# A change to a kernel

A Trainium2 kernel in Tile. Each change is traced through the code before it is run; then its result is given, and at the end why.

## The inputs

From the reference program:

~~~python
D_MODEL = 1024
BATCH = 1
SEQ = 1024
DEPTH = 1
DEC_BATCH = 8
DEC_SEQ = 8
PAST_LEN = 2048
PAGE_SIZE = 128
FOX_HEADS = 8
FOX_HEAD_DIM = 64
GLA_HEADS = 4
GLA_KEY_DIM = 64
GLA_VAL_DIM = 128
GLA_GATE_RANK = 16
GLA_GATE_TAU = 16.0
GLA_CHUNK = 64
Q_BLOCK = 128
FFN_DIM = 2752
NORM_EPS = 1e-6
PROJ_SIZES = (
    FOX_HEADS * FOX_HEAD_DIM,
    FOX_HEADS * FOX_HEAD_DIM,
    FOX_HEADS * FOX_HEAD_DIM,
    FOX_HEADS,
    GLA_HEADS * GLA_KEY_DIM,
    GLA_HEADS * GLA_KEY_DIM,
    GLA_HEADS * GLA_VAL_DIM,
    GLA_HEADS * GLA_VAL_DIM,
    GLA_GATE_RANK,
)
PROJ_WIDTH = sum(PROJ_SIZES)
MIX_WIDTH = FOX_HEADS * FOX_HEAD_DIM + GLA_HEADS * GLA_VAL_DIM
kernel_name = 'fox_gla_parallel_heads_macaron_step'
~~~

The reference program's inputs, by name, type and shape:

~~~text
x_prompt: float32 [1, 1024, 1024]
x_sample: float32 [8, 8, 1024]
cache_k: float32 [1, 160, 128, 8, 64]
cache_v: float32 [1, 160, 128, 8, 64]
cache_logf: float32 [1, 160, 128, 8]
state_gla: float32 [1, 8, 4, 64, 128]
page_table: int32 [8, 16]
ffn1_norm_pre: float32 [1, 1024]
ffn1_w_gu: float32 [1, 1024, 5504]
ffn1_w_down: float32 [1, 2752, 1024]
ffn1_norm_post: float32 [1, 1024]
mix_norm_pre: float32 [1, 1024]
w_in: float32 [1, 1024, 3096]
b_forget: float32 [1, 8]
w_gate_up: float32 [1, 16, 256]
b_gate: float32 [1, 256]
gla_norm: float32 [1, 128]
w_out: float32 [1, 1024, 1024]
mix_norm_post: float32 [1, 1024]
ffn2_norm_pre: float32 [1, 1024]
ffn2_w_gu: float32 [1, 1024, 5504]
ffn2_w_down: float32 [1, 2752, 1024]
ffn2_norm_post: float32 [1, 1024]
~~~

## The kernel

This version passes the check below. Parts that the changes do not touch are left out, as marked.

~~~python
from contextlib import ExitStack
import numpy as np
import concourse.bass as bass
import concourse.tile as tile
from concourse import mybir
from concourse.masks import make_identity
F32 = mybir.dt.float32
F32R = mybir.dt.float32r
I32 = mybir.dt.int32
U8 = mybir.dt.uint8
AF = mybir.ActivationFunctionType
ALU = mybir.AluOpType
AX = mybir.AxisListType
PSUM = bass.MemoryType.PSUM
DRAM = bass.MemoryType.DRAM
P = 128
D = 1024
KB = 8
TP = 1024
TS = 64
T = TP + TS
# ... lines 22 to 27 stand in the diff
GROUPS1 = [[0, 1, 2, 3], [4, 5, 6, 7], [8, 9, 10, 11], [12, 13, 14, 15], [16, 17, 18, 19], [20, 21]]
EPS = 1e-6
NW = 3
NRAWW = 2
NSUMS = 3
NCW = 320
NMM = 3
# ... lines 35 to 42 left out
def run(g):
    for _ in g:
        pass
def together(*gens):
    live = list(gens)
    while live:
# ... lines 49 to 53 left out
class Sums:
    def __init__(self, gate, up, f, first=None):
        self.gate, self.up, self.f = gate, up, f
        self.i = 0 if first is None else first.count
        self.first = first or self
        self.first.count = self.i + 1
    def load(self, s):
        if self.first is self:
            nc = s.nc
            h = KB * P // 2
            lo, hi = slice(0, h), slice(h, 2 * h)
# ... lines 65 to 79 left out
class Feed:
    def __init__(self, step, reqs):
        self.step, self.reqs = step, reqs
        self.raws, self.parts = [], []
        self.taken = self.freed = 0
        self.ahead = NW
    def _raw(self):
# ... lines 87 to 92 left out
        pieces, _ = req
# ... lines 94 to 99 left out
    def _split(self):
# ... lines 101 to 107 left out
        if place is None:
            hi = s.W.tile([P, KB * P], F32R, name=s.uid("wh"), tag="whi", bufs=NW)
            lo = s.W.tile([P, KB * P], F32R, name=s.uid("wl"), tag="wlo", bufs=NW)
        else:
            hi, lo = place()
        s.split(hi[:, :n], lo[:, :n], t[:, :n])
        self.parts.append((hi, lo))
    def pump(self, ahead=None):
        ahead = ahead or self.ahead
        while len(self.parts) < min(len(self.reqs), self.freed + ahead):
            self._split()
        while len(self.raws) < min(len(self.reqs), len(self.parts) + NRAWW):
            self._raw()
        while len(self.raws) < min(len(self.reqs), len(self.parts) + NSUMS) and isinstance(self.reqs[len(self.raws)], Sums):
            self._raw()
    def get(self):
        while len(self.parts) <= self.taken:
            self._split()
        self.taken += 1
        return self.parts[self.taken - 1]
# ... lines 128 to 130 left out
class Part:
    def __init__(self, **kw):
        self.__dict__.update(kw)
    room = rb = end = None
    raw = early = False
    between = {}
class Step:
    def __init__(self, ctx, tc, A, O):
        self.ctx, self.tc, self.nc, self.A, self.O = ctx, tc, tc.nc, A, O
        nc = self.nc
        self.const = ctx.enter_context(tc.tile_pool(name="const", bufs=1))
        self.dram = ctx.enter_context(tc.tile_pool(name="dram", bufs=1, space=DRAM))
        self.n = 0
        self.side, self.quick, self.bg, self.pend = [], [], [], []
        self.ncw, self.ssb, self.xb = NCW, 3, 2
        self.ready = set()
        self.kept, self.later = False, []
# ... lines 148 to 153 stand in the diff
        self.ident = cp.tile([P, P], F32, name="ident")
        make_identity(nc, self.ident)
        self.ones = cp.tile([P, P], F32, name="ones")
        nc.vector.memset(self.ones, 1.0)
        self.mhalf = cp.tile([P, 4], F32, name="mhalf")
        nc.vector.memset(self.mhalf, -0.5)
        self.gain = cp.tile([P, 6, KB], F32, name="gain")
    def uid(self, s):
        self.n += 1
        return f"{s}_{self.n}"
    def split(self, hi, lo, src, noted=False):
        note = self.note if noted else lambda ins: ins
        for ins in (self.nc.scalar.copy(hi, src), self.nc.vector.tensor_tensor(out=lo, in0=src, in1=hi.bitcast(F32), op=ALU.subtract)):
            self.keep(ins)
            note(ins)
    def keep(self, ins):
        if self.kept:
            self.tc.keep_in_program_order(ins)
            self.note(ins)
# ... lines 173 to 178 stand in the diff
        pend, self.pend = self.pend, []
        for fn in pend:
            fn()
    def tick(self, us):
        self.flush()
        self.now += us
        self.step_side()
        self.due += us * self.rate
        while self.due >= 1:
            self.due -= 1
            self.piece()
    def step_side(self, force=False):
        for q in list(self.quick) + self.side[:1]:
            if force or self.now >= q[1]:
                with ExitStack() as st:
                    for ins in self.last.values() if self.pin else ():
                        st.enter_context(self.tc.issue_after(ins))
                    d = next(q[0], self)
                if d is self:
                    (self.quick if q in self.quick else self.side).remove(q)
                else:
                    q[1] = self.now + (d or STEP)
    def beside(self, g, quick=False, begin=False):
        d = next(g, self) if begin else 0.0
        if d is not self:
            (self.quick if quick else self.side).append([g, self.now + (d or 0.0)])
# ... lines 205 to 207 left out
    def in_calm(self):
        while self.kept and not self.calm:
            yield 1.0
    def drain(self, quick=False):
        self.flush()
        while self.quick or (self.side and not quick):
            self.step_side(True)
    def at(self, c0):
        if self.plain:
            return (*self.plain, c0)
        return (*self.ua, c0) if c0 < HALF else (*self.ub, c0 - HALF)
    def mm(self, n):
        return self.pm.tile([P, 512], F32, name=self.uid("mm"), tag="mm", bufs=self.nmm)[:, :n]
    def bank(self, i, n):
        if i < self.nmm:
            return self.mm(n)
        return self.other(n)
    def other(self, n):
        return self.px.tile([P, 512], F32, name=self.uid("mx"), tag="mx", bufs=3)[:, :n]
    def gemm(self, w, c0, n, packed=False):
        nc = self.nc
        hi, lo = w
        xh, xl, o = self.at(c0)
        ps = self.mm(n)
        for k in range(KB):
            s = slice(k * P, k * P + P)
            ops = [(ps, hi[:, s], xh), (ps, hi[:, s], xl), (ps, lo[:, s], xh)]
            if packed:
# ... lines 236 to 242 stand in the diff
        nc = self.nc
        if k < 2:
            sums.append(pool.tile([P, self.ncw], F32, name=self.uid("ss"), tag=f"ss{k}", bufs=self.ssb))
        sq = sums[k] if k < 2 else pool.tile([P, self.ncw], F32, name=self.uid("sq"), tag="sq", bufs=2)
        nc.scalar.activation(out=sq[:, :n], in_=yk, func=AF.Square)
        if k >= 2:
            odd = k % 2 and k < KB - 1
            s = sums[odd][:, :n]
            (nc.gpsimd if odd else nc.vector).tensor_tensor(out=s, in0=s, in1=sq[:, :n], op=ALU.add)
        if k == KB - 2:
            nc.vector.tensor_tensor(out=sums[0][:, :n], in0=sums[0][:, :n], in1=sums[1][:, :n], op=ALU.add)
    def ptile(self, kind):
        tag, bufs = self.banks[kind]
        return self.ps.tile([P, 512], F32, name=self.uid("n" + kind), tag=tag, bufs=bufs)
    def rms(self, sums, n, pool, kind):
        nc = self.nc
        wn = windows(n)
        col = self.ptile(kind)[:, :8]
        for j, o in enumerate(wn):
            nc.tensor.matmul(col[:, 2 * j:2 * j + 2], sums[0][:, o:o + P], self.ones[:, :2], start=True, stop=True)
        return self.rms_col(col, len(wn), pool)
    def rms_col(self, col, m, pool):
# ... lines 265 to 267 left out
        nc.vector.tensor_scalar(vs, col.rearrange("p (j c) -> p j c", c=2)[:, :m, 0], 1.0 / D, EPS, op0=ALU.mult, op1=ALU.add)
        self.pow = nc.gpsimd.tensor_tensor(out=vs, in0=vs, in1=self.mhalf[:, :m], op=ALU.pow).ins
        return vs
    def stat(self, sums, n, pool, out):
        yield self.haste or DREDUCE
        out.append(self.rms(sums, n, pool, "col"))
    def rms_diag(self, vs, pool):
        m = vs.shape[-1]
        dg = pool.tile([P, (self.ncw + P - 1) // P, P], F32, name=self.uid("dg"), tag="dg", bufs=1)
        self.nc.vector.tensor_tensor(out=dg[:, :m], in0=self.ident.unsqueeze(1).to_broadcast([P, m, P]), in1=vs.unsqueeze(2).to_broadcast([P, m, P]), op=ALU.mult)
        return dg
    def rms_rows(self, dg, n):
        rb = self.ptile("rows")
        for j, o in enumerate(windows(n)):
            self.nc.tensor.matmul(rb[:, o:o + P], self.ones, dg[:, j], start=True, stop=True)
        return rb
    def need(self, key):
        while key not in self.ready:
            self.step_side(True)
    def norm(self, y, y0, c0, n, pool, post=None, pre=None, v=None, key=None):
        nc = self.nc
        rows = lambda k: y[:, k, c0 - y0:c0 - y0 + n]
        if v is None:
            sums = []
            for k in range(KB):
                self.square(rows(k), k, n, pool, sums)
            v = [self.rms(sums, n, pool, "col2")]
        if post:
            gi, res, out = post
            xs = []
            def fetch():
                k = 2 * len(xs)
                if k < KB:
                    xs.append(pool.tile([P, 2, self.ncw], F32, name=self.uid("x"), tag="x", bufs=self.xb))
                    nc.sync.dma_start(xs[-1][:, :, :n], res[:, k:k + 2, c0:c0 + n])
            for _ in range(self.xb):
                fetch()
        while not v:
            yield
        yield self.haste / 3 or 2.0
        dg = self.rms_diag(v[0], pool)
# ... lines 309 to 314 stand in the diff
                    yield
                nc.vector.scalar_tensor_tensor(out=rows(k), in0=rows(k), scalar=self.gain[:, gi, k:k + 1], in1=rb[:, :n], op0=ALU.mult, op1=ALU.mult)
                (nc.gpsimd if k % 2 else nc.vector).tensor_tensor(out=rows(k), in0=rows(k), in1=xs[k // 2][:, k % 2, :n], op=ALU.add)
                if k % 2:
                    fetch()
                if k % 4 == 3:
                    s = slice(k - 3, k + 1)
                    nc.sync.dma_start(out[:, s, c0:c0 + n], y[:, s, c0 - y0:c0 - y0 + n])
                if pre is not None:
                    self.square(rows(k), k, n, pool, sums)
            if pre is None:
                self.ready.add((key, c0))
                return
            yield DREDUCE
            v = self.rms(sums, n, pool, "col2")
            yield 1.0
            dg = self.rms_diag(v, pool)
            yield DROWS
        rb = self.rms_rows(dg, n)
        xh, xl, o = self.at(c0)
        for k in range(KB):
            if k and k % 2 == 0:
                yield
            yk = rows(k)
            nc.vector.scalar_tensor_tensor(out=yk, in0=yk, scalar=self.gain[:, pre, k:k + 1], in1=rb[:, :n], op0=ALU.mult, op1=ALU.mult)
            uh, ul = xh[:, k, o:o + n], xl[:, k, o:o + n]
# ... lines 341 to 346 stand in the diff
        tile = lambda: pool.tile([P, 2, self.ncw], F32, name=self.uid("x"), tag="x", bufs=self.xb)[:, :, :n]
        while not self.kept:
            yield 5.0
        self.pin = True
        yield 10.0 if c0 == 0 else 1.0
        sums = []
        for k in range(0, KB, 2):
# ... lines 354 to 357 left out
            for j in range(2):
                self.square(t[:, j], k + j, n, pool, sums)
# ... lines 360 to 362 left out
        v = self.rms(sums, n, pool, "col2")
        yield 3.0
        dg = self.rms_diag(v, pool)
        yield 3.0
        rb = self.rms_rows(dg, n)
        for k in range(0, KB, 2):
            t, x = tile(), tile()
            nc.sync.dma_start(t, raw[:, k:k + 2, c0:c0 + n])
            nc.sync.dma_start(x, res[:, k:k + 2, c0:c0 + n])
            yield 5.0
            yield from self.in_calm()
            for j in range(2):
                nc.vector.scalar_tensor_tensor(out=t[:, j], in0=t[:, j], scalar=self.gain[:, gi, k + j:k + j + 1], in1=rb[:, :n], op0=ALU.mult, op1=ALU.mult)
# ... lines 376 to 378 left out
    def ffn(self, w_gu, w_dn, f):
        nc = self.nc
        hid, sgs, sums = {}, {}, {}
# ... lines 382 to 386 left out
        def gated(t, src, x):
            if f.tanh:
                self.note(nc.scalar.activation(out=t, in_=src, func=AF.Tanh, scale=0.5))
# ... lines 390 to 396 left out
        def rooted(out, src, rb, eng=nc.vector):
            self.note(eng.tensor_tensor(out=out, in0=src, in1=rb, op=ALU.mult))
        def rows(o):
            return None if f.rb is None else f.rb[:, o]
        def release(c0, n, fn):
            held = [] if f.rb is None else [f.hold[c] for c in f.hold if c0 <= c < c0 + n and f.hold[c] is not None]
            held[-1].append(fn) if held else self.soon(fn)
        def sg(hb):
            sgs[hb] = f.H.tile([P, f.n], F32, name=self.uid("sg"), tag="sg", bufs=2)
        def gate(hb, w, c0, n):
            o = slice(c0 - f.b0, c0 - f.b0 + n)
            ps = self.gemm(w, c0, n)
            t, rb = sgs[hb][:, o], rows(o)
            def evac():
                if rb is not None:
                    rooted(t, ps, rb)
                gated(t, ps if rb is None else t, ps)
            release(c0, n, evac)
        def up(hb, w, c0, n):
            o = slice(c0 - f.b0, c0 - f.b0 + n)
            ps = self.gemm(w, c0, n)
            hh, hl = hid[hb]
            t, rb = sgs[hb][:, o], rows(o)
# ... lines 420 to 426 stand in the diff
            o = slice(c0 - f.b0, c0 - f.b0 + n)
            ps = self.gemm(w, c0, n)
            hh, hl = hid[HB_TAIL]
            t, rb = sgs[HB_TAIL][:, o], rows(o)
            def evac():
                x = None
                if f.tanh:
                    x = f.H.tile([P, NCW], F32, name=self.uid("gx"), tag="gx", bufs=1)[64:, :n]
                    nc.scalar.copy(x, ps[:64])
                if rb is not None:
                    rooted(t[64:], ps[:64], rb[:64])
                gated(t[64:], ps[:64] if rb is None else t[64:], x)
                times(t[:64], t[64:], ps[64:])
                if rb is not None:
                    rooted(t[:64], t[:64], rb[:64])
                nc.scalar.copy(hh[:64, o], t[:64])
                nc.scalar.copy(hh[64:, o], t[:64])
                nc.vector.tensor_tensor(out=hl[:64, o], in0=t[:64], in1=hh[:64, o].bitcast(F32), op=ALU.subtract)
                nc.gpsimd.tensor_copy(hl[64:, o], self.zero[64:, :1].to_broadcast([64, n]))
            release(c0, n, evac)
        def down(g, d2, w, wt, c0, n, first, s0=0, sums=None):
            downs(g, [(d2, w, wt, c0, n, s0, sums)], first)
        def downs(g, parts, first):
            pds = {}
            last = g[-1:] if len(g) > 1 else g
            for hbs in ((g[:-1], last) if len(g) > 1 else (g,)):
                for part in parts:
                    d2, w, wt, c0, n, s0, sums = part
                    hi, lo = w
                    o = slice(c0 - f.b0, c0 - f.b0 + n)
                    seq = []
                    for e in range(2):
                        for hb in hbs:
                            i = g.index(hb)
                            hh, hl = hid[hb]
                            s = slice(s0 + (2 * i + e) * P, s0 + (2 * i + e) * P + P)
                            x, xl = hh[:, o], hl[:, o]
                            if hb == HB_TAIL:
                                ops = [(wt[:, e * P:e * P + P], x), (hi[:, s], xl)]
                            else:
                                ops = [(hi[:, s], x), (hi[:, s], xl), (lo[:, s], x)]
                            seq.append(((d2, c0, e), i, ops))
                    for key, i, ops in seq:
# ... lines 470 to 476 stand in the diff
        def evac_down(pds, first, d2, w, wt, c0, n, s0, sums):
            if first and f.room:
                self.need(("sevens", f.b0))
            for e in range(2):
                k = 2 * d2 + e
                yk = f.y[:, k, c0 - f.y0:c0 - f.y0 + n]
                if first:
                    self.note(nc.scalar.copy(yk, pds[d2, c0, e]))
                else:
                    self.note(nc.vector.tensor_tensor(out=yk, in0=yk, in1=pds[d2, c0, e], op=ALU.add))
                if sums is not None and not f.raw:
                    self.square(yk, k, n, f.N, sums)
# ... lines 489 to 494 stand in the diff
                self.beside(f.after(c0, n, v))
        def job_first(g, ws):
            make(g)
            for hb in g:
                sg(hb)
            for i, (c0, n) in enumerate(f.firsts):
                f.first(i)
                if f.room and len(g) == 2 and i == len(f.firsts) - 1 and not f.early:
                    self.beside(sevens(), True)
                tail(ws[0], c0, n)
                if i == len(f.firsts) - 1:
                    self.feed.free(1, NW)
                gate(g[1], ws[1], c0, n)
                up(g[1], ws[2], c0, n)
        def job_gate(g, hb, w, chunks):
            if hb == g[0]:
                make(g)
            if f.room and hb == 2 and HB_TAIL in g and f.rb is None:
                self.beside(sevens(), True)
# ... lines 514 to 519 left out
        def seven(z, w, half, b, done):
            hi, lo = w
# ... lines 522 to 524 left out
            ps = self.mm(n) if z.turn or self.nmm > 3 else self.other(n)
            for k in range(KB // 2):
                s = slice((half * KB // 2 + k) * P, (half * KB // 2 + k + 1) * P)
                ops = [(hi[:, s], xh[:, k]), (hi[:, s], xl[:, k]), (lo[:, s], xh[:, k])]
                for j, (a, x) in enumerate(ops):
                    nc.tensor.matmul(ps, a, x, start=(k == 0 and j == 0), stop=(k == KB // 2 - 1 and j == len(ops) - 1))
                self.tick(len(ops) * n * COL)
# ... lines 532 to 538 left out
        def job_seven(g, hb, i, z, w):
# ... lines 540 to 555 left out
            whole, last = slice(0, 2 * n), hb == g[-1]
# ... lines 557 to 566 left out
            elif i == 2:
                def first(ps):
# ... lines 569 to 571 left out
                seven(z, w, 0, "b21", first)
                def second(ps):
                    add(up[:, a], z.v, ps)
                    if last:
# ... lines 576 to 578 left out
            else:
                def third(ps):
                    add(t[:, b], z.u, ps)
                    if last:
# ... lines 583 to 588 left out
        def sevens():
            n = f.n // 2
            y = f.y
            b11, b12, b21, b22 = [y[:, r, c] for r in (slice(0, 4), slice(4, 8)) for c in (slice(0, n), slice(n, 2 * n))]
            uh, ul, _ = self.at(f.b0)
            f.operands = dict(b11=(uh[:, :4, :n], ul[:, :4, :n]), b21=(uh[:, 4:, :n], ul[:, 4:, :n]), b22=(uh[:, 4:, n:], ul[:, 4:, n:]))
            f.operands.update(f.room())
            for nm, out, p, q in (("t1", b11, b12, b11), ("t3", b12, b22, b12), ("t2", b22, b22, b11), ("t4", b21, b21, b22)):
                for h in (slice(0, 2), slice(2, 4)):
                    with self.tc.issue_after(self.mark):
                        nc.vector.tensor_tensor(out=out[:, h], in0=p[:, h], in1=q[:, h], op=ALU.subtract)
                    yield 1.0
                    hi, lo = f.operands[nm]
                    with self.tc.issue_after(self.mark):
                        self.split(hi[:, h], lo[:, h], out[:, h])
                    yield 1.0
            self.ready.add(("sevens", f.b0))
        f.sevens = sevens
        def job_down(g, d2, w, chunks, final):
            wt = None
# ... lines 609 to 615 stand in the diff
                    s = sums.setdefault(c, [])
                down(g, d2, w, wt, *c, HB_TAIL in g, 0, s)
        def job_last(g, ws, cs):
            self.kept, self.pin, self.haste = False, False, 3.0
            make(g)
# ... lines 621 to 626 stand in the diff
                s = []
                for d2 in range(4):
                    down(g, d2, ws[4 + d2 // 2], None, *c, False, d2 % 2 * 4 * P, s)
        jobs = []
        for g, chunks, kind in f.plan:
            if kind == "jobs":
                jobs += chunks
                continue
            if kind == "first":
                jobs.append(([gu(0), gu(1), gu(2)], lambda *ws, g=g: job_first(g, ws), 1))
                for hb in g[2:]:
                    jobs.append(([gu(2 * hb - 1)], lambda w, g=g, hb=hb, c=chunks: job_gate(g, hb, w, c), 0))
                    jobs.append(([gu(2 * hb)], lambda w, hb=hb, c=chunks: job_up(hb, w, c), 0))
            elif kind == "last":
                up4 = [gu(2 * hb - 1 + i) for hb in g for i in range(2)]
                dn = [[w_dn[d2][:, 2 * P * g[0]:2 * P * (g[-1] + 1)] for d2 in d] for d in ((0, 1), (2, 3))]
                reqs = up4[:3] + [(r, f.place(i)) for i, r in enumerate([up4[3]] + dn)]
                jobs.append((reqs, lambda *ws, g=g, c=chunks: job_last(g, ws, c), 0))
                continue
            elif kind == "sevens":
                for hb in g:
                    z, first = Part(), None
                    for i in range(4):
                        it = Sums(w_gu[2 * hb - 1], w_gu[2 * hb], f, first)
                        first = first or it
                        jobs.append(([it], lambda w, g=g, hb=hb, i=i, z=z: job_seven(g, hb, i, z, w), 0))
            else:
                for hb in g:
                    jobs.append(([gu(2 * hb - 1)], lambda w, g=g, hb=hb, c=chunks: job_gate(g, hb, w, c), 0))
                    jobs.append(([gu(2 * hb)], lambda w, hb=hb, c=chunks: job_up(hb, w, c), 0))
            if g[0] in f.between:
                jobs.append(([], f.between[g[0]], 0))
            fin = kind == "final"
            cs = [c for c in CH if chunks[0][0] <= c[0] < sum(chunks[-1])] if fin and not f.raw else chunks
            ds = []
            if kind == "sevens":
                ds = list(range(3 - len(cs)))
                jobs.append(([[w_dn[d2][:, 2 * P * g[0]:2 * P * (g[-1] + 1)]] for d2 in ds],
# ... lines 665 to 695 left out
class StepA(Step):
# ... lines 697 to 715 left out
    def load_a(self):
        nc, A = self.nc, self.A
        for nm, shape in (("wa2", [P, 256]), ("ba", [P, 2]), ("rst", [P, 256 + TS])):
# ... lines 719 to 728 left out
    def proj_evac(self, u, c0, n, pt):
        nc, O, st = self.nc, self.O, self.st
# ... lines 731 to 737 left out
        elif u < U_GATE:
            i = u - U_FQ if u < U_FK else u - U_FK
            dst = self.qs if u < U_FK else self.ks
            hi, lo = st(F32R), st(F32R)
# ... lines 742 to 788 left out
    def gates(self, c0, n, pt):
        nc, O = self.nc, self.O
# ... lines 791 to 823 left out
        gs = st()
# ... lines 825 to 851 left out
        for s, ah in enumerate((self.st(F32R), self.st(F32R))):
            if s == 0:
                hi = ah
# ... lines 855 to 860 left out
    def past_bias(self, pool, room):
        nc, A = self.nc, self.A
# ... lines 863 to 879 left out
        for h in range(0, 8, 4):
            hi, lo = [self.st(F32R)[:, :4 * P].rearrange("p (h t) -> p h t", t=P) for _ in range(2)]
# ... lines 882 to 892 left out
    def fetch_page(self, n, kind, p, t):
        nc, A = self.nc, self.A
# ... lines 895 to 905 left out
    def first_pages(self, XR):
        nc, A = self.nc, self.A
# ... lines 908 to 918 left out
    def sample(self, X, ps):
        nc, A = self.nc, self.A
# ... lines 921 to 1089 left out
        for _ in range(LEAD):
# ... lines 1091 to 1107 left out
class StepB(StepA):
    def setup_b(self, B, w):
        nc, A = self.nc, self.A
        cst = lambda nm, shape, dt=F32: B.tile(shape, dt, name=self.uid(nm), tag=nm, bufs=1)
        for nm, shape, dt in (("gnorm", [P, 1], F32), ("bsel", [TS, NB], F32)):
# ... lines 1113 to 1144 left out
        return self.ps.tile(list(shape) or [P, 512], F32, name=self.uid(nm), tag="aux", bufs=self.naux)
# ... lines 1146 to 1165 left out
    def fox_scores(self, c, i, ld, B, w):
        nc = self.nc
        ka, kb, qa, qb, _ = ld
# ... lines 1169 to 1173 left out
        for o in range(0, n, 512):
            m = min(512, n - o)
            end = o + m == n
# ... lines 1177 to 1195 left out
    def fox_out(self, c, h, v, pT, B, put):
# ... lines 1197 to 1201 left out
        last = q0 // P + 1
# ... lines 1203 to 1263 left out
        for _ in range(GLOAD):
# ... lines 1265 to 1276 left out
        for _ in range(GPOOL):
# ... lines 1278 to 1337 left out
    def gla_post(self, ti, put, B):
        nc, A = self.nc, self.A
# ... lines 1340 to 1393 left out
        dg = gt("gsq", (P, 4, P))
        nc.vector.tensor_tensor(out=dg[:n, :, :n], in0=self.ident[:n, :n].unsqueeze(1).to_broadcast([n, 4, n]), in1=rv[:n].unsqueeze(2).to_broadcast([n, 4, n]), op=ALU.mult)
        yield
        rb = self.aux("rb", P, 4, P)
# ... lines 1398 to 1421 left out
    def proj_jobs(self, units, chunks, hook=None):
        def job(j, u, w):
            if hook is not None:
                hook(j)
            if u == U_GATE:
                hi, lo = [t.rearrange("p (k m) -> p k m", m=P) for t in w]
# ... lines 1428 to 1431 left out
    def wout_jobs(self, chunks, f):
# ... lines 1433 to 1446 left out
        for c in chunks:
            cs = c if isinstance(c, list) else [c]
            parts = [(p0, m, []) for p0, m in cs]
# ... lines 1450 to 1454 left out
    def pool(self, name, keep=False, **kw):
        st = self.ctx if keep else ExitStack()
        return st.enter_context(self.tc.tile_pool(name=name, bufs=1, reuse_waits="tile", **kw)), st.close
    def second(self, p4):
        nc = self.nc
        self.ps, closep = self.pool("psX", space=PSUM)
# ... lines 1461 to 1467 left out
        self.ps, closep = self.pool("psB1", space=PSUM)
# ... lines 1469 to 1487 left out
        self.ps, _ = self.pool("ps5", keep=True, space=PSUM)
        self.banks = dict(col=("col", 1), col2=("col", 1), rows=("rows", 1))
        self.ncw, self.ssb, self.xb = NCW, 3, XB
        R, _ = self.pool("R", keep=True, side="right")
        self.ub = [R.tile([P, KB, H1N], F32R, name=f"ub2{i}") for i in range(2)]
        p4.y = R.tile([P, KB, H1N], F32, name="y1")
        p4.R = R
        for c0, n in CH[2:]:
            s = slice(c0 - HALF, c0 - HALF + n)
            nc.sync.dma_start(p4.y[:, :, s], self.mixd[:, :, s])
        for _ in range(4):
            yield
        for c0, n in CH[2:]:
            s = slice(c0 - HALF, c0 - HALF + n)
            for a in range(0, KB, 2):
                self.split(self.ub[0][:, a:a + 2, s], self.ub[1][:, a:a + 2, s], p4.y[:, a:a + 2, s])
                yield
    def whole(self):
        tc, nc, A, O = self.tc, self.nc, self.A, self.O
        self.setup_a()
        self.y0d = self.dram.tile([P, KB, HALF], F32, name="y0d")
        self.h1 = self.dram.tile([P, KB, T], F32, name="h1")
        self.h2 = self.dram.tile([P, KB, T], F32, name="h2")
# ... lines 1511 to 1513 left out
        self.W, _ = self.pool("W", keep=True)
        UA, _ = self.pool("UA", keep=True)
        self.ua = [UA.tile([P, KB, HALF], F32R, name=f"ua{i}") for i in range(2)]
        flata = [u.rearrange("p k n -> p (k n)") for u in self.ua]
        UB, close_ub = self.pool("UB", side="right")
# ... lines 1519 to 1521 left out
        self.ps, close_ps = self.pool("ps1", space=PSUM)
        self.naux = 1
        F, close_f = self.pool("F")
        y0 = F.tile([P, KB, HALF], F32, name="y0")
        y1 = F.tile([P, KB, H1N], F32, name="y1")
        G = GROUPS
        MID = [(0, 512), (512, 256), (768, 320)]
        def sums(f, room, old, first=lambda: None):
            m, n = KB // 2 * f.n // 2, f.n // 2
            def rooms():
                cut = lambda r, i: [t[:, i * m:i * m + m].rearrange("p (k n) -> p k n", k=KB // 2) for t in r]
                more = [f.H.tile([P, m], F32R, name=f"t4{i}", tag=f"t4{i}", bufs=1) for i in range(2)] if f.n > HALF else room
                return {f"t{i + 1}": cut(room, i) if i < 3 else cut(more, i % (4 if more is room else 3)) for i in range(4)}
            def olds():
                first()
                y, h = old().rearrange("p k n -> p (k n)"), KB * P // 2
                f.temps = [y[:, 4 * h + i * n:4 * h + i * n + n] for i in range(3)]
                return y[:, :2 * h], y[:, 2 * h:3 * h], y[:, 3 * h:4 * h]
# ... lines 1540 to 1562 stand in the diff
                    nc.scalar.activation(out=t, in_=yk, func=AF.Square)
                for a, b in ((0, 2), (1, 3), (4, 5), (6, 7)):
                    if k == b:
                        (nc.vector if a > 3 else nc.gpsimd).tensor_tensor(out=sq[a], in0=sq[a], in1=sq[b], op=ALU.add)
            return [sq[a] for a in (0, 1, 4, 6)]
        def begin(feed):
# ... lines 1569 to 1578 stand in the diff
            feed._split()
            feed._raw()
            self.keep(fetch0(1, 0, 4))
            fetch0(1, 4, 4)
            self.kept = False
            for i in (1, 5):
                nc.vector.tensor_scalar(self.gain[:, i, :], self.gain[:, i, :], 0.5, None, op0=ALU.mult)
# ... lines 1586 to 1588 left out
        def roots0():
            for i, (c0, n) in enumerate(CH[:2]):
                with ExitStack() as st:
                    for ins in (self.pow, copy.ins) if i else ():
                        st.enter_context(self.tc.issue_after(ins))
# ... lines 1594 to 1596 left out
                col = self.ptile("col2")[:, :8]
                for a, t in enumerate(sq):
                    for j, o in enumerate(wn):
# ... lines 1600 to 1602 left out
                dg = self.rms_diag(v, F)
# ... lines 1604 to 1608 left out
                rb = self.rms_rows(dg, n)
                copy = nc.scalar.copy(rbs[:, c0:c0 + n], rb[:, :n])
                if i == 0:
                    self.kept = True
                    self.keep(copy)
                    plain0(1, range(KB // 2, KB))
                    self.kept = False
                    self.ready.add("plain")
                held, f1a.hold[c0] = f1a.hold[c0], None
                for fn in held:
                    fn()
                done0.append(c0)
# ... lines 1621 to 1635 stand in the diff
                self.beside(roots0(), True, True)
                self.beside(scale0())
                self.beside(rows1())
            else:
                self.need("plain")
        def next0():
            self.flush()
            for c in CH[:2]:
                self.need(("f1", c[0]))
            self.plain = f1a.rb = None
            self.beside(f1a.sevens(), True)
        v1 = {c: [] for c in CH[2:]}
        def rows1():
            while not self.kept:
                yield 5.0
            yield 20.0
            for k in range(0, KB, 2):
                nc.sync.dma_start(y1[:, k:k + 2], A["xT"][:, k:k + 2, HALF:])
                yield 10.0
            for (c0, n), v in v1.items():
                s = []
                for k in range(KB):
                    if k % 2 == 0:
                        yield from self.in_calm()
                    self.square(y1[:, k, c0 - HALF:c0 - HALF + n], k, n, F, s)
# ... lines 1661 to 1664 left out
                v.append(self.rms(s, n, F, "col2"))
        def next1():
            self.kept = self.pin = False
            for c in CH[2:]:
                self.beside(self.norm(y1, HALF, *c, F, pre=0, key="f1", v=v1[c]))
        def ahead1():
            self.flush()
            for c in CH[2:]:
# ... lines 1673 to 1682 left out
        def plan1(chunks, then, m, G=G):
# ... lines 1684 to 1687 left out
        f1a.rb, f1a.hold = rbs, {c: [] for c, _ in CH[:2]}
        f1b = Part(b0=HALF, n=H1N, y=y1, y0=HALF, H=F, N=F, tanh=False, firsts=CH[2:], first=lambda i: self.need(("f1", CH[3][0])), early=True,
                   plan=plan1(MID[1:], next2, 5),
                   after=lambda c0, n, v: self.norm(y1, HALF, c0, n, F, (1, A["xT"], self.h1), 2, v, "p"))
# ... lines 1692 to 1717 left out
        def start3():
# ... lines 1719 to 1729 left out
            Y, _ = self.pool("Y0", keep=True)
            p3.y = Y.tile([P, KB, HALF], F32, name="y0")
# ... lines 1732 to 1743 left out
            def first():
# ... lines 1745 to 1758 left out
        p4 = Part()
        def mid3():
# ... lines 1761 to 1763 left out
            f2.H, p4.close = self.pool("H")
            XR, p4.close_pages = self.pool("XR")
# ... lines 1766 to 1769 left out
        jobs += j3[:UNITS1] + [([], mid3, 0)] + self.wout_jobs([CH[:2]], w0) + j3[UNITS1:]
        f2 = Part(b0=0, n=HALF, y0=0, tanh=True, firsts=CH[:2],
                  first=lambda i: self.need(("f2", CH[i][0])))
        def start4():
            self.drain(True)
            self.need(("f2", CH[1][0]))
# ... lines 1776 to 1779 left out
            self.bg, self.due = [self.second(p4)], 0.0
        def mid4():
            self.finish_bg()
            f2.N = w1.N = f3.N = p4.R
            w1.y = f3.y = p4.y
        w1 = Part(y0=HALF, after=lambda c0, n, v: self.norm(p4.y, HALF, c0, n, p4.R, (3, self.h1, self.h2), 4, v, "f2"))
        def after2(c0, n):
            nc.sync.dma_start(self.y0d, p3.y)
            for c in CH[:2]:
                self.beside(self.later_norm(self.y0d, *c, p4.R, (5, self.h2, O["yT"])))
            self.ready.add("spilt")
        f2.raw = True
        f2.after = after2
        H0 = MID[:1]
        f2.plan = [(G[0], H0, "first")] + [(g, H0, "mid") for g in G[1:INSERT]]
        f2.plan += [(None, [([], mid4, 0)] + self.wout_jobs(CH[2:], w1), "jobs")]
        f2.plan += [(g, H0, "mid") for g in G[INSERT:6]] + [(G[6], H0, "final")]
# ... lines 1797 to 1805 stand in the diff
            p4.close()
            ahead(NW)
            f3.H, _ = self.pool("H2", keep=True)
            self.px, _ = self.pool("px", keep=True, space=PSUM)
        jobs.append(([], start5, 0))
# ... lines 1811 to 1816 stand in the diff
    return np.ascontiguousarray(t.T.reshape(d // P, P, n).transpose(1, 0, 2))
def blk(w):
    k, n = w.shape
    return np.ascontiguousarray(w.reshape(k // P, P, n // P, P).transpose(2, 1, 0, 3).reshape(n // P, P, k))
def ffn_w(wgu, wd):
    F = wd.shape[0]
    g, u = wgu[:, :F], wgu[:, F:]
# ... lines 1824 to 1827 left out
    w1 = blk(np.concatenate(cols, axis=1))
    tail = wd[nf * P:]
    rows = np.concatenate([tail, tail, wd[:nf * P]], axis=0)
    w2 = rows.reshape(nf + 1, P, 4, 256).transpose(2, 1, 0, 3).reshape(4, P, (nf + 1) * 256)
    return w1, np.ascontiguousarray(w2)
NU=25
def win(w):
    o=np.cumsum([0,512,512,512,8,256,256,512,512,16])
    fq,fk,fv,ff,gq,gk,gv,gg,ga=[w[:,o[i]:o[i+1]] for i in range(9)]
    gate=np.zeros((w.shape[0],128),w.dtype); gate[:,:16]=ga; gate[:,32:40]=ff
    return blk(np.concatenate([fq,fk,gate,fv,gg,gq,gk,gv],axis=1))
def consts():
    c={}
    i=np.arange(128)
    c['later']=((i[:,None]//16==i[None]//16)&(i[:,None]%16>i[None]%16)).astype(np.float32)
    t=np.arange(64); s_,q_=i[:,None,None]//16%2,i[:,None,None]%8; p_=np.arange(4)[None,:,None]
    c['smask']=np.where((t//8==2*p_+s_)&(t%8<=q_),0,-1e30).astype(np.float32)
    r=np.ones((128,256+64),np.float32); r[:,0:256:128]=0; r[:,256::8]=0; c['rst']=r
    s=np.zeros((128,128),np.float32)
# ... lines 1847 to 1851 left out
    lm=np.zeros((128,7,128),np.int32)
    for l,m in enumerate((64,32,16,8,4,2,1)):
        lm[:,l,:]=(i[:,None]//(2*m)==i[None]//(2*m))&(i[:,None]%(2*m)<m)&(i[None]%(2*m)>=m)
    c['lmask']=lm
    c['cmask']=np.where(i[None]<=i[:,None],0,-1e30).astype(np.float32)
    b=np.zeros((64,8),np.float32)
    for a in range(8): b[8*a:8*a+8,a]=1
    c['bsel']=b
    return c
def cache(ck,cv,cl,pt):
    ck=ck[0][:,::-1]; cv=cv[0][:,::-1]; cl=cl[0][:,::-1]
    n=ck.shape[0]
    k=np.ascontiguousarray(ck.reshape(n,128,4,128).transpose(0,3,2,1)).reshape(n,128,512)
    v=np.ascontiguousarray(cv).reshape(n,128,512)
# ... lines 1866 to 1875 stand in the diff
    r['wout']=blk(i['w_out'][0])
    r['wa2']=np.ascontiguousarray(i['w_gate_up'][0]); r['ba']=np.ascontiguousarray(i['b_gate'][0].reshape(2,128).T); r['bf']=np.ascontiguousarray(i['b_forget'].reshape(8,1))
    r['gnorm']=np.ascontiguousarray(i['gla_norm'].reshape(128,1))
    r['state']=np.ascontiguousarray(i['state_gla'][0].reshape(8,2,128,128).transpose(0,2,1,3))
# ... lines 1880 to 1886 stand in the diff
    sp=lambda a,*s:(c(a[:1024]).reshape(1,1,1024,*s),c(a[1024:1088]).reshape(1,8,8,*s))
    kp,ks=sp(k,8,64); vp,vs=sp(v,8,64); lp,ls=sp(lf,8)
    return (c(y[:1024]).reshape(1,1024,1024),c(y[1024:]).reshape(8,8,1024),kp,vp,lp,c(r['gp'].transpose(1,0,2)).reshape(1,1,4,64,128),
            ks,vs,ls,c(r['gs'].transpose(0,2,1,3)).reshape(1,8,4,64,128))
def kernel(**inputs):
    import concourse.bacc as bacc
    from concourse.bass_utils import run_bass_kernel_spmd
    arrays = prep({k: np.asarray(v) for k, v in inputs.items()})
    nc = bacc.Bacc("TRN2", target_bir_lowering=False, num_devices=1)
    A = {n: nc.dram_tensor("in_" + n, a.shape, mybir.dt.from_np(a.dtype), kind="ExternalInput").ap() for n, a in arrays.items()}
    O = {n: nc.dram_tensor("out_" + n, s, mybir.dt.from_np(np.dtype(d)), kind="ExternalOutput").ap() for n, (s, d) in OUTS.items()}
    with tile.TileContext(nc) as tc:
        with ExitStack() as ctx:
            StepB(ctx, tc, A, O).whole()
    res = run_bass_kernel_spmd(nc, [{"in_" + n: a for n, a in arrays.items()}], core_ids=[0])
    return finish({n: res.results[0]["out_" + n] for n in OUTS})
~~~

## The check

Each version is built for the chip and then run in the instruction-level simulator with its race detector on. The run must end, and the outputs must be finite and agree with the reference within bounds. A version can fail by a data race, a semaphore race, a deadlock, NaN or inf, wrong values, a read of memory that it has not written, or a refusal by the build. The simulator fills memory that was never written with NaN and refuses most reads of bytes that still belong to an earlier tile. Tile gives a tile its slot at its first write; tiles of one tag take their slots in the order in which the code first writes them, while other ready work may be reordered; a deadlock over slots is found when the kernel is built.

## Change 1, to the kernel above

~~~diff
--- before.py
+++ after.py
@@ -22,6 +22,7 @@
 HALF = 512
 H1N = T - HALF
 CH = [(0, 256), (256, 256), (512, 256), (768, 320)]
+LASTN = 256
 NHB = 22
 HB_TAIL = 0
 GROUPS = [[0, 1], [2, 3, 4, 5], [6, 7, 8, 9], [10, 11, 12, 13], [14, 15, 16, 17], [18, 19], [20, 21]]
@@ -148,6 +149,7 @@
         self.last, self.pin = {}, True
         self.calm, self.haste = False, 0.0
         self.plain, self.begin = None, lambda feed: None
+        self.held = False
         self.rate = self.due = self.now = 0.0
         self.banks = dict(col=("col", 1), col2=("col", 1), rows=("rows", 1))
         cp = self.const
@@ -173,6 +175,11 @@
     def note(self, ins):
         self.last[ins.ins.engine] = ins.ins
         return ins
+    def matmul(self, *a, **kw):
+        ins = self.nc.tensor.matmul(*a, **kw)
+        if self.held:
+            self.tc.keep_in_program_order(ins)
+            self.held = False
     def soon(self, fn):
         self.pend.append(fn)
     def flush(self):
@@ -236,7 +243,7 @@
                 ops = [(ps[:64], hi[:, s][:, :64], xl), ops[0]]
                 ops = ops if k else ops[::-1]
             for j, (out, a, x) in enumerate(ops):
-                nc.tensor.matmul(out, a, x[:, k, o:o + n], start=(k == 0 and j == 0), stop=(k == KB - 1 and j == len(ops) - 1))
+                self.matmul(out, a, x[:, k, o:o + n], start=(k == 0 and j == 0), stop=(k == KB - 1 and j == len(ops) - 1))
             self.tick(len(ops) * n * COL)
         return ps
     def square(self, yk, k, n, pool, sums):
@@ -309,6 +316,7 @@
         yield self.haste / 3 or DROWS
         if post:
             rb = self.rms_rows(dg, n)
+            self.held = self.haste > 0
             sums = []
             for k in range(KB):
                 if k and k % 2 == 0:
@@ -341,6 +349,37 @@
             nc.scalar.copy(uh, yk)
             (nc.gpsimd if k % 2 else nc.vector).tensor_tensor(out=ul, in0=yk, in1=uh.bitcast(F32), op=ALU.subtract)
         self.ready.add((key, c0))
+    def end_begin(self, e):
+        nc = self.nc
+        spare = [u[:, 6:8].rearrange("p a n -> p (a n)").bitcast(F32).rearrange("p (k n) -> p k n", n=e.n) for u in self.ua]
+        m = spare[0].shape[1]
+        for i, t in enumerate(spare):
+            nc.sync.dma_start(t, e.res[:, i * m:i * m + m, e.c0:e.c0 + e.n])
+        e.res = [spare[k // m][:, k % m] for k in range(KB)]
+        e.dg = self.W.tile([P, KB, P], F32, name="gdiag", tag="wraw", bufs=NRAWW)
+        nc.gpsimd.tensor_tensor(out=e.dg, in0=self.ident.unsqueeze(1).to_broadcast([P, KB, P]), in1=self.gain[:, e.gi, :].unsqueeze(2).to_broadcast([P, KB, P]), op=ALU.mult)
+    def end_norm(self, e):
+        nc = self.nc
+        parts = [(b, h) for h in range(2) for b in range(e.n // P)]
+        tile = lambda tag: [self.W.tile([P, D], F32, name=self.uid(tag), tag=tag, bufs=NW) for _ in range(e.n // P)]
+        v = self.rms(e.sums, e.n, e.pool, "col2")
+        xt, out = tile("whi"), tile("wlo")
+        for b, h in parts:
+            ps = self.mm(512)
+            for i in range(4):
+                nc.tensor.transpose(ps[:, i * P:i * P + P], e.res[4 * h + i][:, b * P:b * P + P], self.ident)
+            nc.scalar.copy(xt[b][:, 512 * h:512 * h + 512], ps)
+        yt = []
+        for j, (b, h) in enumerate(parts):
+            ps = self.other(512) if j < 3 else self.mm(512)
+            for k in range(4 * h, 4 * h + 4):
+                o = e.c0 - e.y0 + b * P
+                nc.tensor.matmul(ps[:, k % 4 * P:k % 4 * P + P], e.y[:, k, o:o + P], e.dg[:, k], start=True, stop=True)
+            yt.append(ps)
+        for (b, h), ps in zip(parts, yt):
+            o = slice(512 * h, 512 * h + 512)
+            nc.vector.scalar_tensor_tensor(out=out[b][:, o], in0=ps, scalar=v[:, b:b + 1], in1=xt[b][:, o], op0=ALU.mult, op1=ALU.add)
+            nc.sync.dma_start(e.out[b * P:b * P + P, o], out[b][:, o])
     def later_norm(self, raw, c0, n, pool, post):
         nc = self.nc
         gi, res, out = post
@@ -420,7 +459,7 @@
             def evac():
                 self.mark = self.note(times(t, t, ps)).ins
                 if rb is not None:
-                    rooted(t, t, rb, nc.gpsimd if n == HALF else nc.vector)
+                    rooted(t, t, rb, nc.gpsimd if n == HALF and hb == 2 else nc.vector)
                 self.split(hh[:, o], hl[:, o], t, True)
             release(c0, n, evac)
         def tail(w, c0, n):
@@ -470,7 +509,7 @@
                         if key not in pds:
                             pds[key] = self.bank(len(pds), n)
                         for j, (a, x) in enumerate(ops):
-                            nc.tensor.matmul(pds[key], a, x, start=(i == 0 and j == 0), stop=(i == len(g) - 1 and j == len(ops) - 1))
+                            self.matmul(pds[key], a, x, start=(i == 0 and j == 0), stop=(i == len(g) - 1 and j == len(ops) - 1))
                         self.tick(len(ops) * n * COL)
                     if hbs is last:
                         self.soon(lambda part=part: evac_down(pds, first, *part))
@@ -489,6 +528,9 @@
             if sums is not None and d2 == 3:
                 if f.raw:
                     f.after(c0, n)
+                    return
+                if f.end and c0 == f.end.c0:
+                    f.end.sums = sums
                     return
                 v = []
                 self.beside(self.stat(sums, n, f.N, v), True)
@@ -609,7 +651,7 @@
             if HB_TAIL in g:
                 wt = f.H.tile([P, 2 * P], F32R, name=self.uid("wt"), tag="wt", bufs=2)
                 nc.scalar.copy(wt[:64, :], w[0][:64, :2 * P].bitcast(F32))
-                nc.vector.tensor_copy(wt[64:, :], w[1][64:, :2 * P].bitcast(F32))
+                nc.scalar.copy(wt[64:, :], w[1][64:, :2 * P].bitcast(F32))
             for c in chunks:
                 s = None
                 if final:
@@ -621,6 +663,10 @@
             for hb in g:
                 sg(hb)
             for c in cs:
+                if f.end and c[0] == f.end.c0:
+                    self.end_begin(f.end)
+                    while self.side:
+                        self.step_side(True)
                 for i, hb in enumerate(g):
                     gate(hb, ws[2 * i], *c)
                     up(hb, ws[2 * i + 1], *c)
@@ -1540,23 +1586,24 @@
             f.room, f.old = rooms, olds
         rbs = y1[:, 0, :HALF]
         self.plain = [u[:, :, :HALF] for u in self.ub]
+        flat1 = y1.rearrange("p k n -> p (k n)")
+        x0 = [flat1[:, HALF + i * KB * 256:HALF + (i + 1) * KB * 256].rearrange("p (k n) -> p k n", n=256) for i in range(2)]
         def fetch0(i, k, m):
-            s = slice(CH[i][0], sum(CH[i]))
-            return nc.sync.dma_start(y0[:, k:k + m, s], A["xT"][:, k:k + m, s])
+            return nc.sync.dma_start(x0[i][:, k:k + m], A["x0"][i, :, k:k + m])
         def plain0(i, ks=range(KB)):
             s = slice(CH[i][0], sum(CH[i]))
             for k in ks:
                 hi, lo = [u[:, k, s] for u in self.plain]
-                self.keep(nc.scalar.activation(out=hi, in_=y0[:, k, s], func=AF.Copy, scale=self.gain[:, 0, k:k + 1]))
-                self.keep(nc.vector.scalar_tensor_tensor(out=lo, in0=y0[:, k, s], scalar=self.gain[:, 0, k:k + 1], in1=hi.bitcast(F32), op0=ALU.mult, op1=ALU.subtract))
+                self.keep(nc.scalar.activation(out=hi, in_=x0[i][:, k], func=AF.Copy, scale=self.gain[:, 0, k:k + 1]))
+                self.keep(nc.vector.scalar_tensor_tensor(out=lo, in0=x0[i][:, k], scalar=self.gain[:, 0, k:k + 1], in1=hi.bitcast(F32), op0=ALU.mult, op1=ALU.subtract))
         def squares0(i):
-            s, n = slice(CH[i][0], sum(CH[i])), CH[i][1]
+            n = CH[i][1]
             sq = []
             for k in range(KB):
                 tag, bufs = [("ss0", self.ssb), ("ss1", self.ssb), ("sq", 2)][k // 3]
                 t = F.tile([P, self.ncw], F32, name=self.uid("sq"), tag=tag, bufs=bufs)[:, :n]
                 sq.append(t)
-                yk = y0[:, k, s]
+                yk = x0[i][:, k]
                 if k < 4:
                     nc.gpsimd.tensor_tensor(out=t, in0=yk, in1=yk, op=ALU.mult)
                 else:
@@ -1569,10 +1616,9 @@
             self.kept = True
             nc.scalar.activation(out=rbs[:, :1], in_=self.zero, func=AF.Silu)
             nc.scalar.dma_start(self.gain, A["gains"])
-            fetch0(0, 0, 2)
+            fetch0(0, 0, 4)
             feed._raw()
-            self.keep(fetch0(0, 2, 2))
-            fetch0(0, 4, 4)
+            self.keep(fetch0(0, 4, 4))
             feed._raw()
             feed._split()
             plain0(0)
@@ -1621,15 +1667,16 @@
         def scale0():
             while len(done0) < 2:
                 yield 1.0
-            for c0, n in CH[:2]:
+            for i, (c0, n) in enumerate(CH[:2]):
                 s = slice(c0, c0 + n)
                 for k in range(KB):
                     yk, uh, ul = y0[:, k, s], self.ua[0][:, k, s], self.ua[1][:, k, s]
-                    nc.vector.scalar_tensor_tensor(out=yk, in0=yk, scalar=self.gain[:, 0, k:k + 1], in1=rbs[:, s], op0=ALU.mult, op1=ALU.mult)
-                    nc.scalar.copy(uh, yk)
-                    (nc.gpsimd if k % 2 else nc.vector).tensor_tensor(out=ul, in0=yk, in1=uh.bitcast(F32), op=ALU.subtract)
+                    nc.vector.scalar_tensor_tensor(out=yk, in0=x0[i][:, k], scalar=self.gain[:, 0, k:k + 1], in1=rbs[:, s], op0=ALU.mult, op1=ALU.mult)
+                    if i == 0 or k >= KB // 2:
+                        nc.scalar.copy(uh, yk)
+                        nc.gpsimd.tensor_tensor(out=ul, in0=yk, in1=uh.bitcast(F32), op=ALU.subtract)
                     if k % 2:
-                        yield 2.5
+                        yield 2.0
                 self.ready.add(("f1", c0))
         def first1(i):
             if i == 0:
@@ -1797,9 +1844,10 @@
         jobs.append(([], start4, 0))
         jobs += self.ffn(A["wgu2"], A["wd2"], f2)
         f3 = Part(b0=HALF, n=H1N, y0=HALF, tanh=False, firsts=CH[2:],
-                  plan=[(G[0], MID[1:], "first")] + [(g, MID[1:], "sevens") for g in G[1:6]] + [(G[6], [(HALF, 320), (HALF + 320, 256)], "last")],
+                  plan=[(G[0], MID[1:], "first")] + [(g, MID[1:], "sevens") for g in G[1:6]] + [(G[6], [(HALF, T - LASTN - HALF), (T - LASTN, LASTN)], "last")],
                   place=lambda i: lambda: [u[:, 2 * i:2 * i + 2].rearrange("p a n -> p (a n)") for u in self.ua],
-                  after=lambda c0, n, v: self.norm(p4.y, HALF, c0, n, p4.R, (5, self.h2, O["yT"]), None, v))
+                  after=lambda c0, n, v: self.norm(p4.y, HALF, c0, n, p4.R, (5, self.h2, O["yT"]), None, v),
+                  end=Part(c0=T - LASTN, n=LASTN, y0=HALF, gi=5, res=self.h2, out=O["yL"]))
         sums(f3, flata, lambda: p3.y, lambda: self.need("spilt"))
         f3.first = lambda i: self.need(("f2", CH[2 + i][0]))
         def start5():
@@ -1811,6 +1859,8 @@
         jobs += self.ffn(A["wgu2"], A["wd2"], f3)
         self.work(jobs)
         self.drain()
+        f3.end.y, f3.end.pool = p4.y, p4.R
+        self.end_norm(f3.end)
 def tokT(a):
     t = a.reshape(-1, a.shape[-1])
     n, d = t.shape
@@ -1866,10 +1916,11 @@
     l=np.ascontiguousarray(cl.transpose(0,2,1)).reshape(n,1024)
     return dict(ck=k,cv=v,clf=l,pt_col=np.ascontiguousarray(pt.reshape(128,1)),pt_row=np.ascontiguousarray(pt.reshape(1,128)))
 f='float32'
-OUTS={'yT':((128,8,1088),f),'kT':((4,128,1088),f),'vT':((4,128,1088),f),'logf':((9,128,8),f),'gp':((128,2,128),f),'gs':((8,128,2,128),f)}
+OUTS={'yT':((128,8,832),f),'yL':((256,1024),f),'kT':((4,128,1088),f),'vT':((4,128,1088),f),'logf':((9,128,8),f),'gp':((128,2,128),f),'gs':((8,128,2,128),f)}
 def prep(i):
     x=np.concatenate([i['x_prompt'].reshape(1024,1024),i['x_sample'].reshape(64,1024)])
     r={'xT':tokT(x),'win':win(i['w_in'][0])}
+    r['x0']=np.ascontiguousarray(r['xT'][:,:,:512].reshape(128,8,2,256).transpose(2,0,1,3))
     g=np.stack([i[k][0] for k in ('ffn1_norm_pre','ffn1_norm_post','mix_norm_pre','mix_norm_post','ffn2_norm_pre','ffn2_norm_post')])
     r['gains']=np.ascontiguousarray(g.reshape(6,8,128).transpose(2,0,1))
     for n in '12': r['wgu'+n],r['wd'+n]=ffn_w(i[f'ffn{n}_w_gu'][0],i[f'ffn{n}_w_down'][0])
@@ -1880,7 +1931,7 @@
     r.update(consts()); r.update(cache(i['cache_k'],i['cache_v'],i['cache_logf'],i['page_table']))
     return r
 def finish(r):
-    y=r['yT'].transpose(2,1,0).reshape(1088,1024)
+    y=np.concatenate([r['yT'].transpose(2,1,0).reshape(832,1024),r['yL']])
     un=lambda a:a.transpose(2,0,1).reshape(1088,8,64)
     k,v=un(r['kT']),un(r['vT']); lf=r['logf'].reshape(-1,8)
     c=np.ascontiguousarray
~~~

### Trace

1. Inventory, in diff order.
 - `LASTN = 256`; `self.held`; wrapper `matmul`, which pins one PE instruction.
 - `gemm` and `downs` issue through the wrapper; `norm` sets `held` when `haste > 0`.
 - `end_begin`: DMAs `h2` into `ua[:, 6:8]`, builds `gdiag` under tag `wraw`. `end_norm`: tags `whi`, `wlo`, PSUM tags `mm`, `mx`, `col`; output `yL`.
 - `up`: `rooted` moves to VectorE for hb other than 2. `evac_down`: early returns. `job_down`: the `wt[64:]` copy moves to ScalarE. `job_last`: calls `end_begin`.
 - `x0`: two views over `y1`; `fetch0`, `plain0` and `squares0` use them.
 - `begin`: larger first fetch. `scale0`: reads `x0`, writes `y0`, and writes `ua` only under a condition.
 - f3 gains `end`; `yT` shrinks to 832 columns; `yL` and `x0` are added on the host.

2. `held` and `matmul`. The flag is cleared by the next gemm or down matmul, which is then pinned. The wrapper returns nothing, and neither caller uses a result. Operands and start/stop flags are the same. `keep_in_program_order` on one PE instruction adds order in the direction of the trace. No printed line makes that instruction depend on a later one.

3. `end_begin` shapes. `u[:, 6:8]` has 2·512 = 1024 columns, and n=256 gives four rows, so m=4. The DMAs cover h2 rows 0..3 and 4..7 at columns 832..1087. `e.res[k] = spare[k//4][:, k%4]` covers k=0..7. Does `place` overlap? For i=0..2 it takes `u[:, 0:2]`, `2:4`, `4:6`, so 6:8 is separate. The sevens room on `flata` uses 3·1152 = 3456 elements and does reach row 6, but those products are traced before `job_last`, and Tile orders the overwrite. This closes.

4. Who writes h2 at 832..1087? `w1.after` runs `norm` on CH[3] = (768,320) with out `self.h2`. `f3.first` needs ("f2", 768), and that key is added after the output DMAs are traced. The DRAM read follows the write.

5. `gdiag` is [P,8,128] fp32, 4096 bytes, in one of two `wraw` slots. `job_last` is entered with all its weights in hand, and its requests end the feed, so no later raw tile needs that slot. Its operands are in SBUF, which is legal for GpSimd. `gains` row 5 was halved in `begin`, as the ordinary norm uses it.

6. `end_norm`. parts = (0,0),(1,0),(0,1),(1,1). `whi` and `wlo` take two tiles each of NW=3. Each transpose fills 128 of 512 columns. The diagonal matmul gives y[:, token]^T @ diag(gain), with tokens on partitions: `o = 832-512+b*128` = 320 and 448, ending at 576 = H1N. Four groups with start=True share a bank on disjoint columns, one matmul each. The Trainium skill's PSUM page says a `first_mm` clears bits, not data, so finished groups stand. The products go to three `mx` banks and one `mm`. The STT has one PSUM input, `ps`, and SBUF `xt`. The scalar `v[:, b:b+1]` has tokens on partitions, matching `col` from `rms`. Values agree with y·gain·rstd + res.

7. `f.end.sums`. The last chunk is c0=832, `f.end.c0` = 832, and sums is stored at d2=3. `drain` flushes the pending work before `end_norm`. `Part.end` is None elsewhere, so the new test is harmless. The other chunk (512,320) ends at 832 and matches yT's width; columns 0..511 come from `later_norm`. `finish` joins 832 and 256 rows.

8. `x0` size. `flat1` has 8·576 = 4608 columns. x0[0] is 512..2559 and x0[1] is 2560..4607, ending exactly at the tile. `rbs` is 0..511, so no overlap. Host `x0` is [2,128,8,256], matching the fetch slices.

9. Can `rows1` overwrite `x0` before `scale0` reads it? Of the `side` queue, `step_side` steps only `self.side[:1]`, and `scale0` is queued first. `rows1` therefore starts only when `scale0` is exhausted. roots0's brief `kept` is not seen by it. Closed.

10. `fetch0` no longer writes `y0`. `scale0` writes all of `y0[:, k, s]` for both chunks before adding ("f1", c0), and `next0` needs both keys before `sevens`. `b12` of `y0` is present. The `wt` copy on ScalarE takes partitions 64..127 to the same partitions, which is legal. `rooted` on VectorE reads SBUF operands and is legal.

11. `if i == 0 or k >= KB // 2:` guards the `ua` writes. For i=0, k=0..7: columns 0..255 are written. For i=1, k=4..7: columns 256..511 are written. For i=1, k=0..3 neither ua[0] nor ua[1] is written at columns 256..511. Who reads them? In `sevens`, operands are `uh[:, :4, :n]`, `uh[:, 4:, :n]`, `uh[:, 4:, n:]` with n=256. The missing quadrant b12 is not an operand, since T1 and T3 come from `y`. Sevens alone would be safe.

12. Ordinary gemms in f1a after `next0` remain. That job sets `self.plain = None`, after which `at(c0)` returns `(*self.ua, c0)` for c0 < 512, and `gemm` reads `x[:, k, o:o + n]` for every k in 0..7. A part's last group is likely one with `fin = kind == "final"` (or of kind "last"). Both those kinds trace ordinary gate/up; "final" falls in the `else` branch with `job_gate` and `job_up`. For the last group [20, 21] over columns 0..511, k=0, the moving operand takes in `ua[0][:, 0, 256:512]`.

13. Could another line fill it? `sevens` subtracts in place in `y`, and its splits go to `f.operands` t1..t4. `plain0` writes `ub`. `norm` with key "f1" is called for CH[2:] only. Nothing printed writes that quadrant before f1a ends. `plan1`'s body and lines 665 to 695 are left out, so whether f1a's last group really takes the ordinary path is inferred from the kinds printed.

14. Weighing. The end path and the x0 aliasing close. The open fault is the skipped quadrant of `ua`, read by the ordinary gemms that close f1a. `ua` is a fresh tile at this point, so those bytes were never written, and the read would be met on every schedule. The forecast is a read of unwritten memory, with doubt left by the unseen plan.

Verdict before the run: it reads memory that it has not written, or goes out of bounds (chance of passing: 40 in 100).

### Result

The version read memory that it had not written, or went out of bounds.

~~~text
RuntimeError: Attempt to read data for sbuf tensor ua0_99 (id: 13) accessed memory that's partially uninitialized
~~~

## Trying a fix

Step 11 names the guard and steps 12 and 13 the likely reader: `ua0` is `self.ua[0]`, whose rows 0..3, columns 256..511, `scale0` skips. A repair can write that quadrant of both tiles before `("f1", 256)` is ready. `scale0` suits, because `sevens` later overwrites `b12` in `y0`.

~~~diff
--- before.py
+++ after.py
@@ -1673,7 +1673,6 @@
                     yk, uh, ul = y0[:, k, s], self.ua[0][:, k, s], self.ua[1][:, k, s]
                     nc.vector.scalar_tensor_tensor(out=yk, in0=x0[i][:, k], scalar=self.gain[:, 0, k:k + 1], in1=rbs[:, s], op0=ALU.mult, op1=ALU.mult)
-                    if i == 0 or k >= KB // 2:
-                        nc.scalar.copy(uh, yk)
-                        nc.gpsimd.tensor_tensor(out=ul, in0=yk, in1=uh.bitcast(F32), op=ALU.subtract)
+                    nc.scalar.copy(uh, yk)
+                    nc.gpsimd.tensor_tensor(out=ul, in0=yk, in1=uh.bitcast(F32), op=ALU.subtract)
                     if k % 2:
                         yield 2.0
~~~

Both chunks now write all eight rows of `ua[0]` and `ua[1]` before their keys are added, so any gemm after `next0` finds columns 0..511 filled. No tile is added; only four more copies and four more subtractions are traced, so space is unchanged. The remaining risk is a later fault that the early stop hid, above all in `end_begin` and `end_norm`, or a left-out line that conflicts with the `x0` views. Chance of passing: 85 in 100.

The patched version passed the check.

The run confirms that writing the skipped quadrant in `scale0` is enough to pass the check; the patched version was not run on a chip. It does not show which job read the quadrant, since `plan1` is left out and the try named its reader only as likely. The patch cures the fault and gives up one part of the change, the saved writes.

## Why change 1 failed

A readiness key must not be set before the writes of each byte that its readers take in are traced, unless another write of that byte, with the value that the reader needs, is traced before the read; a version can fail by a read of memory that it has not written. Before the change, `scale0` wrote `uh` and `ul` for every k of both chunks, so `("f1", c0)` held for any reader. A chip would be harmed too (not run): if ordinary matmuls take in that quadrant, as the trace infers, they would multiply whatever bytes the SBUF held.

The trace in hindsight. The forecast was right. Steps 11 and 12 decided it. Steps 12 and 13 rested on the left-out body of `plan1` and lines 665 to 695 for the claim that f1a ends on the ordinary path; the failing run supports some read of `ua` that takes in unwritten bytes, without naming the reader. Step 5 rested on the unseen end of the feed. The patched version keeps `end_begin`, `end_norm` and the `x0` views unchanged and passed, so those doubts are settled for the simulator only.

To carry over. When a change skips writes to a tile because one special path does not read them, list every other path that reads the tile after the readiness key is set, and run each one's index range over the skipped part.
